# A change to a kernel

A Trainium2 kernel in raw Bass. Each change is traced through the code before it is run; then its result is given, and at the end why.

## The inputs

From the reference program:

~~~python
D_MODEL = 1024
BATCH = 1
SEQ = 256
DEPTH = 2
GRID_W = 64
CTX_LEN = 256
ROPE_BASE = 10000.0
EPS = 1e-6
N_MOD = 6
N_EVEN = (DEPTH + 1) // 2
N_ODD = DEPTH // 2
ATTN_BLK = 128
CONV_W = 4
CONV_PAD = (2, 1)
MLA_HEADS = 8
MLA_NOPE = 64
MLA_ROPE = 32
MLA_QK = MLA_NOPE + MLA_ROPE
MLA_V = 64
MLA_Q_RANK = 384
MLA_KV_RANK = 256
LRU_WIDTH = 512
LRU_BLOCKS = 8
LRU_BLOCK_DIM = LRU_WIDTH // LRU_BLOCKS
LRU_C = 8.0
AB_IN = MLA_Q_RANK + MLA_KV_RANK + MLA_ROPE + 2 * LRU_WIDTH
AB_OUT = MLA_HEADS * MLA_V + LRU_WIDTH
SWA_HEADS = 8
SWA_KV_HEADS = 2
SWA_HD = 64
WINDOW = 128
SSD_HEADS = 8
SSD_HD = 64
SSD_INNER = SSD_HEADS * SSD_HD
SSD_STATE = 128
SSD_GROUPS = 2
SSD_CHUNK = 128
SSD_CONV_DIM = SSD_INNER + 2 * SSD_GROUPS * SSD_STATE
CD_IN = SWA_HEADS * SWA_HD + 2 * SWA_KV_HEADS * SWA_HD + SSD_INNER + SSD_CONV_DIM + 2 * SSD_HEADS
CD_OUT = SWA_HEADS * SWA_HD + SSD_INNER
N_EXPERTS = 32
N_GROUPS = 4
EXPERTS_PER_GROUP = N_EXPERTS // N_GROUPS
TOP_K = 2
~~~

The reference program's inputs, by name, type and shape:

~~~text
x: float32 [1, 256, 1024]
c: float32 [1, 1024]
ctx: float32 [1, 256, 1024]
c_ctx: float32 [1024]
ada_w: float32 [2, 1024, 6144]
ada_b: float32 [2, 6144]
norm1_g: float32 [2, 1024]
norm2_g: float32 [2, 1024]
ab_w_in: float32 [1, 1024, 1696]
ab_w_out: float32 [1, 1024, 1024]
mla_q_norm_g: float32 [1, 384]
mla_w_q_up: float32 [1, 384, 768]
mla_kv_norm_g: float32 [1, 256]
mla_w_kv_up: float32 [1, 256, 1024]
mla_q_head_g: float32 [1, 96]
mla_k_head_g: float32 [1, 96]
lru_conv_w: float32 [1, 4, 512]
lru_conv_b: float32 [1, 512]
lru_w_a: float32 [1, 2, 8, 64, 64]
lru_b_a: float32 [1, 2, 512]
lru_w_x: float32 [1, 2, 8, 64, 64]
lru_b_x: float32 [1, 2, 512]
lru_lambda: float32 [1, 2, 512]
cd_w_in: float32 [1, 1024, 2320]
cd_w_out: float32 [1, 1024, 1024]
swa_q_head_g: float32 [1, 64]
swa_k_head_g: float32 [1, 64]
swa_sink: float32 [1, 8]
ssd_conv_w: float32 [1, 4, 1024]
ssd_conv_b: float32 [1, 1024]
ssd_a_log: float32 [1, 2, 8]
ssd_dt_bias: float32 [1, 2, 8]
ssd_d: float32 [1, 2, 8]
ssd_norm_g: float32 [1, 512]
router_w: float32 [1024, 32]
router_b: float32 [32]
moe_w_gate: float32 [2, 32, 1024, 512]
moe_w_up: float32 [2, 32, 1024, 512]
moe_w_down: float32 [2, 32, 512, 1024]
~~~

## The kernel

This version passes the check below. Parts that the changes do not touch are left out, as marked.

~~~python
import numpy as np
from contextlib import ExitStack
import concourse.bass as bass
from concourse import mybir
F32 = mybir.dt.float32
I32 = mybir.dt.int32
U32 = mybir.dt.uint32
ALU = mybir.AluOpType
ACT = mybir.ActivationFunctionType
AX = mybir.AxisListType
P = 128
D = 1024
KC = D // P
SEQ = 256
NT = 4
LT = SEQ // P
# ... lines 17 to 19 left out
BANK = 512
QR, KVR, RP = 384, 256, 32
NH, NOPE, QK, VD = 8, 64, 96, 64
# ... lines 23 to 27 left out
NE, NG, EPG, TOPK, DE = 32, 4, 8, 2, 512
MB = 32
# ... lines 30 to 35 left out
    def __init__(self, engine, sem):
        self.engine, self.sem, self.n = engine, sem, 0
# ... lines 38 to 54 left out
class Core:
    def __init__(self, nc, ctx, ins, outs):
        self.nc, self.ctx, self.i, self.o = nc, ctx, ins, outs
        self.n_sem, self.stage_sems = 0, []
        def sb(name, n, dt=F32, rows=P):
            return ctx.enter_context(nc.sbuf_tensor("sb_" + name, [rows, n], dt))
        self.ring = [sb("ring0", 12288), sb("ring1", 12288)]
        self.x_flat = sb("x", NT * D)
        self.h_flat = sb("h", NT * D)
        self.ht_flat = sb("ht", NT * D)
        self.scr = sb("scratch", 15360)
        self.x = cut(self.x_flat, 0, NT, D)
        self.h = cut(self.h_flat, 0, NT, D)
        self.ht = cut(self.ht_flat, 0, KC, T)
        self.ident = sb("ident", P)
        self.cols_ab = sb("cols_ab", 49)
        self.cols_cd = sb("cols_cd", 44)
        self.stat = sb("stat", 184)
        self.bound = sb("bound", 2 * NE + 2, I32, 1)
        self.slot = sb("slot", 2 * NT, U32)
        self.wsel = sb("wsel", 2 * NT)
        self.ps = [ctx.enter_context(nc.psum_tensor(f"bank{b}", [P, BANK], F32)) for b in range(8)]
        self.mod = nc.dram_tensor("mod", [2, 2 * NMOD * D], F32).ap()
        self.sorted_out = nc.dram_tensor("sorted_out", [(MAXB[0] + 1) * MB, D], F32).ap()
        self.act_chain = Chain(nc.scalar, self.sem("act_chain"))
        self.dve_chain = Chain(nc.vector, self.sem("dve_chain"))
        self.pool_chain = Chain(nc.gpsimd, self.sem("pool_chain"))
        self.stage_sems = []
# ... lines 83 to 91 left out
    def bank(self, b, *dims):
        return cut(self.ps[b], 0, *dims)
    def hold_clock(self, out, n):
        width = out.shape[1] // P
        for _ in range(n):
            self.nc.tensor.matmul(out.rearrange("p (a f) -> p a f", f=P), self.ident[:],
                                  self.ident[:].unsqueeze(1).to_broadcast([P, width, P]), start=True, stop=True, skip_group_check=True)
class Modulation:
    CH = NMOD * D // BANK
    Q = P // 32
    def __init__(self, c, segments, ring, tables, condk):
        self.c, self.segments = c, segments
        self.chunks = [(layer, ch) for layer, lo, hi in segments for ch in range(lo, hi)]
        self.n = len(self.chunks)
        self.ring = [cut(r, at, KC, BANK) for r, at in ring]
        self.scales = [a for a, (_, ch) in enumerate(self.chunks) if ch // 2 % 3 == 1]
        self.bias = tables[:, 0:self.n * P]
        self.gain = tables[:, self.n * P:(self.n + len(self.scales)) * P]
        self.n_loads = self.Q * (len(segments) + len(self.scales) // 2)
        self.condk = cut(condk, 0, KC, 32)
        self.silu = cut(c.stat, 160, 2, KC)
# ... lines 113 to 121 left out
    def load_weights(self, engine, a, done):
        layer, ch = self.chunks[a]
        w = self.c.i["ada_w"].rearrange("l (p k) m -> p l k m", k=KC)[:, layer]
        engine.dma_start(self.ring[a % len(self.ring)], w[:, :, ch * BANK:(ch + 1) * BANK]).then_inc(done, 16)
    def load_half_slot(self, engine, a, done):
        layer, ch = self.chunks[a]
# ... lines 128 to 144 left out
    def load_tables(self, engine, done):
        i, Q = self.c.i, self.Q
        for q in range(Q):
            at = 0
            for layer, lo, hi in self.segments:
                src = i["ada_b"][layer].rearrange("(ch q n) -> q ch n", q=Q, n=P)[q]
                engine.dma_start(self.rows_of(self.bias, q, at, at + hi - lo), src[lo:hi].partition_broadcast(2)).then_inc(done, 16)
                at += hi - lo
            for pair in range(len(self.scales) // 2):
                layer, ch = self.chunks[self.scales[2 * pair]]
                src = i[f"norm{ch // 6 + 1}_g"][layer].rearrange("(ch q n) -> q ch n", q=Q, n=P)[q]
                engine.dma_start(self.rows_of(self.gain, q, 2 * pair, 2 * pair + 2), src.partition_broadcast(2)).then_inc(done, 16)
    def product(self, a, bank, part=0):
        w = self.ring[a % len(self.ring)]
        for k in range(KC):
            for q in range(self.Q):
                last = self.c.nc.tensor.matmul(self.c.ps[bank][32 * q:32 * q + 32, part * P:part * P + P], self.condk[:, k, :], w[:, k, q * P:(q + 1) * P],
                                               start=k == 0, stop=k == KC - 1)
        return last
    def finish(self, a, bank, done, part=0):
        v = self.c.nc.vector
        row = self.bias[:, a * P:(a + 1) * P]
        last = v.tensor_tensor(row, self.c.ps[bank][:, part * P:part * P + P], row, ALU.add)
# ... lines 168 to 179 left out
def first_stage(c, md, first_chunk, other_chunks):
# ... lines 181 to 196 left out
    modcol, norm_cols = cut(c.scr, 12288, 2, 2, KC), c.scr[:, 12320:12320 + 3 * KC]
    shift_b, scale_b, gain = (norm_cols[:, j * KC:(j + 1) * KC] for j in range(3))
    streams = [(c.ident[:], i["ident"]), (c.x[:, 0:LT, :], i["x"].rearrange("b (t p) d -> p (b t) d", p=P)),
# ... lines 200 to 203 left out
    product, rows_out, rows_turned, shift_ready, scale_ready = (
        c.sem(x) for x in ("ada_product", "ada_rows_copied", "ada_rows_turned", "shift_columns", "scale_columns"))
    rows_copied = c.sem("columns_copied")
    W = LT * P
    ss, eps = c.stat[:, 0:NT], c.stat[:, NT:NT + 1]
    rows = cut(c.ring[0], 0, md.n, P)
    eps_set, means, roots, scaled, turned = (c.sem(x) for x in ("eps_set", "square_means", "roots_ready", "rows_scaled", "x_turned"))
# ... lines 211 to 221 left out
    with nc.Block() as block:
# ... lines 223 to 255 left out
        def _(pe):
# ... lines 257 to 264 left out
            def turn(s, b):
                for t in range(s * LT, (s + 1) * LT):
                    pe.wait_ge(scaled, t + 1)
                    for k in (2 * b, 2 * b + 1):
                        last = nc.tensor.transpose(c.bank(4 * (1 - s) + b, 2, LT, P)[:, k % 2, t % LT, :], c.h[:, t, k * P:(k + 1) * P], c.ident[:])
                last.then_inc(turned, 1)
# ... lines 271 to 330 left out
def mod_row(c, stream, layer, slot, n=1):
# ... lines 332 to 356 left out
def conv_channels(c, dst, src, m, w_cols, b_col, width, streams=2):
    nc, step = c.nc, c.dve_chain.step
    out, src = dst[:, m, :].rearrange("p (s t) -> p s t", s=2)[:, 0:streams], src[:, m, 0:streams]
# ... lines 360 to 389 left out
class MixerAB:
    def __init__(self, c):
        self.tm = cut(c.scr, 0, NT, TM)
        self.xrp = cut(c.scr, 2688, 4, 2, SEQ + 4)
        self.gr = cut(c.scr, 4768, 4, T)
        self.wq = cut(c.scr, 6816, QR // P, NH * QK)
        self.wkv = cut(c.scr, 9120, KVR // P, NH * (NOPE + VD))
        self.kt = cut(c.scr, 11168, NH, T)
        self.wg = cut(c.scr, 11168, 2, 4, P)
        self.cqt = cut(c.h_flat, 0, QR // P, T)
        self.ckvt = cut(c.h_flat, QR // P * T, KVR // P, T)
        o = (QR + KVR) // P * T
        self.qg, self.kg = c.h_flat[:, o:o + QK], c.h_flat[:, o + QK:o + 2 * QK]
        self.rope = cut(c.h_flat, o + 2 * QK, 2, LT, 2, RP // 4)
        self.rope_flat = c.h_flat[:, o + 2 * QK:o + 2 * QK + 64]
        self.turns = [cut(c.h_flat, o + 2 * QK + 64 + 128 * j, 2, 2 * LT, 2, RP // 4) for j in range(2)]
        self.kv_sum, self.rope_sum, self.gain_cols = (c.stat[:, a:a + NT] for a in (4, 16, 20))
        self.lam = c.scr[:, 15264:15272]
        self.sp = [c.scr[:, 15272 + 8 * j:15280 + 8 * j] for j in range(3)]
        self.qt = cut(c.ht_flat, 0, NH, T)
        self.wo = cut(c.ring[1], 0, KC, D)
        self.v = cut(c.ring[1], 10240, NT, NH * VD)
        self.junk = [c.ring[1][:, 8192 + t * (KVR + RP):8192 + (t + 1) * (KVR + RP)] for t in range(NT)]
        self.xc, a0, gi0, th0, b0, self.hs = (cut(c.ring[0], 2048 * j, 4, T) for j in range(6))
        a1, gi1 = (cut(c.h_flat, 2048 * j, 4, T) for j in range(2))
        th1 = cut(c.scr, 13216, 4, T)
        self.lru = [(a0, gi0, th0, b0, self.hs), (a1, gi1, th1, self.xc, th1)]
        self.work = [c.scr[:, 2688 + j * NH * QK:2688 + (j + 1) * NH * QK] for j in range(2)]
        self.sq = [c.ring[1][:, 8704 + j * NH * QK:8704 + (j + 1) * NH * QK] for j in range(2)]
        self.attn_t = cut(c.scr, 6816, 4, T)
        self.p = cut(c.scr, 2688, 4, T)
        self.pt = cut(c.h_flat, 2048, 4, 4, P)
CHUNKS_AB = [(TM, LRU), (0, QR), (TM + LRU, LRU), (QR, KVR + RP)]
def project_lru_stage(c, m, w_in, md, ada_in):
    nc, i = c.nc, c.i
    S = c.sem
    cb = c.cols_ab
    NB = 4
    units = [(0, j, m.xrp[:, j, :, 2:2 + SEQ]) for j in range(4)]
# ... lines 429 to 431 left out
    by_vector = range(4, 12)
    zeros, cleared, parts = S("zeros_ready"), S("spare_blocks_cleared"), range(NE * MB, c.sorted_out.shape[0], P)
    product, out_a, out_v = S("proj_product"), S("proj_copied_act"), S("proj_copied_dve")
# ... lines 435 to 441 left out
        S(x) for x in ("log_a_ready", "tanh_ready", "a_ready", "root_in_ready", "root_ready", "lru_gate_gelu"))
# ... lines 443 to 447 left out
    def source(u):
        dst = units[u][2]
        src = c.ps[u % NB][:, 0:int(np.prod(dst.shape[1:]))]
        return src.rearrange("p (a b) -> p a b", b=dst.shape[2]) if len(dst.shape) == 3 else src
    with nc.Block() as block:
        @block.sync
        def _(sp):
            for d in range(2):
                for g, name in enumerate(("lru_w_a", "lru_w_x")):
                    for half in range(2):
                        src = i[name][0, d].rearrange("(j two) r q -> two r j q", two=2)[half]
# ... lines 459 to 520 left out
        def _(act):
# ... lines 522 to 561 left out
            for t in range(NT):
                u = by_vector[-1] + 1 + t
                copy_out(u)
                latent, turned = (c.ps[u % NB][:, 0:KVR], c.ps[u % NB][:, KVR:KVR + RP])
# ... lines 566 to 568 left out
        def _(dve):
# ... lines 570 to 584 left out
            def scan(d):
# ... lines 586 to 590 left out
                turn = slice(None, None, -1) if d else slice(None)
# ... lines 592 to 635 left out
def mla_stage(c, m, md, ada_in, used, next_chunks):
    nc, i = c.nc, c.i
    S = c.sem
    lat_mean, lat_root, lat_norm, lat_turned, cq_t, ckv_t = (
        S(x) for x in ("latent_mean", "latent_root", "latent_normed", "latent_turned", "cq_turned_copied", "ckv_turned_copied"))
    up_squared, gains_set = S("up_squared"), S("gain_columns_set")
    up, up_out, mean_r, root_r, head_ready, head_turned, head_copied = (
        S(x) for x in ("up_product", "up_copied", "head_mean", "head_root", "head_ready", "head_turned", "head_t_copied"))
    query_turned = S("query_latent_turned")
    small_in, preset, tables_in, columns = S("mla_small_in"), S("mod_tables_preset"), S("mod_tables_in"), S("cond_columns")
# ... lines 646 to 661 left out
    with nc.Block() as block:
# ... lines 663 to 745 left out
        def _(act):
# ... lines 747 to 751 left out
            def copy_up(n):
# ... lines 753 to 763 left out
                if n >= NT:
                    for q in range(2):
                        nc.scalar.activation(m.v[:, t, q * 4 * VD:(q + 1) * 4 * VD].rearrange("p (h f) -> p h f", h=4),
                                             parts[q][:, :, NOPE:], ACT.Copy).then_inc(up_out, 1)
# ... lines 768 to 774 left out
            act.wait_ge(small_in, 16 * 7)
            for n in range(N):
# ... lines 777 to 780 left out
                for q in range(2):
                    last = nc.scalar.activation(dst_t[0:QK, 4 * q:4 * q + 4, t * P:(t + 1) * P], c.bank(q, 4, P)[0:QK, :, :], ACT.Copy,
                                                scale=m.gain_cols[0:QK, col:col + 1])
# ... lines 784 to 790 left out
        def _(dve):
            step, go, v = c.dve_chain.step, c.dve_chain.go, nc.vector
            v.tensor_scalar(lat, lat, 1.0 / KVR, EPS, ALU.mult, ALU.add).then_inc(lat_mean, 1)
            dve.wait_ge(small_in, 16 * 7)
            for which, g in enumerate((m.qg, m.kg)):
                halves = g[:, NOPE:].rearrange("p (a two f) -> p a two f", a=2, two=2)
# ... lines 797 to 845 left out
def attention_stage(c, units, q_of, k_of, v_of, scale, dst_t, p, pt, sink=None, mask=None, sp_work=None, sp_end=None, md=None, out=None, store_rows=None, ada_in=None, freed=None, norm=None):
    nc = c.nc
    n = len(units)
    pairs = n // 2
    scored, masked, nmax_r, exp_r, p_ready, turned, pt_ready, product, out_r = (
# ... lines 851 to 862 left out
    moe, ready, junk, squared_at = norm
# ... lines 864 to 868 left out
    with nc.Block() as block:
# ... lines 870 to 902 left out
        def _(pe):
# ... lines 904 to 909 left out
            def turn(u):
                pe.wait_ge(p_ready, u + 1)
                if u >= 2:
                    pe.wait_ge(pt_ready, u - 1)
                for k in keys(u):
                    last = nc.tensor.transpose(c.bank(4 + u % 2, 4, P)[:, k, :], p[:, u % 4, k * P:(k + 1) * P], c.ident[:])
                last.then_inc(turned, 1)
            def values(j):
                pe.wait_ge(pt_ready, 2 * j + 2)
                if j:
                    pe.wait_ge(out_r, j)
# ... lines 921 to 925 left out
                last.then_inc(product, 1)
            score(0)
            score(1)
            for j in range(pairs):
# ... lines 930 to 932 left out
                if j in out_after:
                    u, steps = out_after[j]
                    pe.wait_ge(out.wo_in, 16)
                    if steps.start == 0:
                        pe.wait_ge(out_r, by_tile * (u // 2 + 1))
                    if out_before(j):
                        pe.wait_ge(out_added, out_before(j))
                    if md:
                        pe.wait_ge(ada_done, sum(len(ada_after[b]) for b in ada_after if b < j))
                    out.product(u, 7, steps).then_inc(out_product, 1)
                for part, a in enumerate(ada_after.get(j, ())):
# ... lines 944 to 947 left out
                    else:
                        pe.wait_ge(ada_done, a - part)
                    pe.wait_ge(ada_in[a % len(md.ring)], 16 * (a // len(md.ring) + 1))
                    md.product(a, 7, part).then_inc(ada_product, 1)
                for u in (2 * j, 2 * j + 1):
                    if mask and j < min(out_after):
                        c.hold_clock(c.ps[7][:], 1)
# ... lines 955 to 961 stand in the diff
                h, t, k0 = units[u]
                s = u % 4
                act.wait_ge(nmax_r, u + 1)
                if u >= 4:
                    act.wait_ge(turned, u - 3)
                nc.scalar.activation(p[:, s, k0 * P:T], c.ps[s][:, k0 * P:T], ACT.Exp, bias=nm[s], scale=scale,
# ... lines 968 to 972 left out
            for u in range(n):
                act.wait_ge(turned, u + 1)
                if u >= 4:
                    act.wait_ge(product, u // 2 - 1)
                k0 = units[u][2]
                nc.scalar.activation(pt[:, u % 4, k0:NT, :], c.bank(4 + u % 2, 4, P)[:, k0:NT, :], ACT.Copy).then_inc(pt_ready, 1)
                if u + 2 < n:
                    exponential(u + 2)
                if u == squared_at:
                    for t, adds in ready:
                        act.wait_ge(out_added, adds)
                        nc.scalar.activation(junk(t), c.x[:, t, :], ACT.Square, scale=D ** -0.5, accum_out=moe.sum_sq[:, t:t + 1]).then_inc(squared, 1)
            act.wait_ge(eps_set, 1)
            act.wait_ge(squared, len(ready))
# ... lines 987 to 989 left out
        def _(dve):
# ... lines 991 to 1009 left out
            def copy_out(j):
                h, t, _ = units[2 * j]
                dve.wait_ge(product, j + 1)
                nc.vector.tensor_copy(dst_t[:, h // 2, t * P:(t + 1) * P], c.ps[6][:, 0:P]).then_inc(out_r, 1)
# ... lines 1014 to 1020 left out
            for u in range(n):
# ... lines 1022 to 1034 left out
                if u % 2:
                    for part, a in enumerate(ada_after.get(j, ())):
# ... lines 1037 to 1039 left out
                        md.finish(a, 7, ada_done, part)
                    if j in out_after:
                        if out_before(j) == 0:
                            dve.wait_ge(out.gate_in, 16 * len(out.streams))
                        dve.wait_ge(out_product, out_before(j) + 1)
                        if out_before(j):
                            dve.wait_ge(out_added, out_before(j))
                        out.add(out_after[j][0], 7, out.tmps[0]).then_inc(out_added, 1)
            copy_out(pairs - 1)
# ... lines 1049 to 1058 stand in the diff
        self.tmps = [c.scr[:, at:at + BANK] for at in tmps_at]
# ... lines 1060 to 1071 stand in the diff
        c.dve_chain.step(v.tensor_tensor(tmp, c.ps[bank][:], self.gates[t // LT][:, cols], ALU.mult))
        return v.tensor_tensor(c.x[:, t, cols], c.x[:, t, cols], tmp, ALU.add)
class MoE:
    def __init__(self, c, layer):
        self.layer = layer
        self.nt = nt = NT if layer == 0 else LT
        self.small_in = c.sem("router_in")
        self.gate_in = c.sem("expert_gate_in")
        self.cols_in = c.sem("mod_columns_in")
# ... lines 1081 to 1084 left out
        self.semaphores = [self.small_in, self.gate_in, self.cols_in, *self.gu_in, *self.down_in, *self.last_gu_in, *self.last_down_in]
# ... lines 1086 to 1088 left out
        self.rw = cut(c.scr, 0, KC, NE)
        self.rb = c.scr[:, 256:288]
        self.count = c.scr[:, 288:320]
        self.before = cut(c.scr, 320, 2, P)
# ... lines 1093 to 1107 left out
        self.key, self.place, self.back, self.ahead = (c.scr[:, 2064 + 32 * j:2096 + 32 * j] for j in range(4))
# ... lines 1109 to 1111 left out
        self.modcol = cut(c.scr, 3024 if layer else 1868, 2, 2, KC)
        self.stack = c.scr[:, 1900:1932]
        self.steps = c.scr[:, 1932:1932 + nt * P // MB]
        self.part = c.scr[:, 2448:2448 + T]
        self.pairs = cut(c.scr, 2448, 2, nt, NE)
# ... lines 1117 to 1138 left out
        self.spare_down = {RING + a: (place, c.sem(f"spare_down_in{a}")) for a, place in enumerate(places[:1 + layer])}
        self.semaphores += [done for _, done in self.spare_down.values()]
        self.pair = cut(c.scr, 4096, NT, 2, D)
        self.gate = [c.ht[:, 0:4, s * LT * P:(s + 1) * LT * P] for s in range(2)]
def output_front_stage(c, m, tiles, ahead, out, sp_work):
    nc, nt = c.nc, m.nt
    S = c.sem
    product, taken = S("out_product"), S("out_added")
    means, roots, scaled, turned, ht_ready, ht_odd, h_ready = (
        S(x) for x in ("square_means", "roots_ready", "rows_scaled", "x_turned", "ht_ready", "ht_odd", "h_ready"))
    part_logits, part_copied, logits, scored, chosen, ranked, stacked = (
        S(x) for x in ("part_logits", "part_copied", "router_logits", "router_scores", "experts_chosen", "ranks", "ident_stacked"))
# ... lines 1151 to 1154 left out
        ahead_rows, ahead_col, places = c.ps[1][:, P:P + NE], c.ps[1][0:NE, P + 64:P + 65], c.bank(1, 3, NE)
    else:
        ahead_rows, ahead_col, places = c.ps[4][:, 0:NE], c.ps[5][0:NE, 0:1], c.bank(6, 3, NE)
    streams = range(nt // LT)
# ... lines 1159 to 1168 stand in the diff
        return (4, 5) if t % LT == 0 else (6, 7)
    with nc.Block() as block:
        @block.sync
        def _(sp):
            sp_work(sp)
            sp.wait_ge(product, left)
            load_matrix(c, m, sp, 1, 1, "moe_w_gate")
            if m.layer == 0:
                load_matrix(c, m, sp, 1, 1, "moe_w_up")
                sp.wait_ge(taken, left)
                load_gate_up(c, m, sp, 2, 2)
            else:
                sp.wait_ge(taken, left)
                load_matrix(c, m, sp, 2, 2, "moe_w_down")
            sp.wait_ge(part_logits, len(streams))
# ... lines 1184 to 1186 left out
        def _(act):
            def root(t):
                if t >= first_tile:
                    act.wait_ge(taken, 2 * (t - first_tile) + 2)
                nc.scalar.activation(c.h[:, t, :], c.x[:, t, :], ACT.Square, scale=D ** -0.5, accum_out=ss[:, t:t + 1]).then_inc(means, 1)
                act.wait_ge(means, t - ahead + 1)
                nc.scalar.activation(ss[:, t:t + 1], ss[:, t:t + 1], ACT.Sqrt, bias=m.eps).then_inc(roots, 1)
            def evict(s, banks):
# ... lines 1195 to 1213 stand in the diff
                act.wait_ge(rows_back, t + 1)
                for half in range(2):
                    last = nc.scalar.activation(c.h[:, t, half * BANK:(half + 1) * BANK], c.ps[back_banks(t)[half]][:], ACT.Copy)
                last.then_inc(h_ready, 1)
        @block.tensor
        def _(pe):
            def turn(t):
# ... lines 1221 to 1265 stand in the diff
                for t in range(s * LT, (s + 1) * LT):
                    last = nc.tensor.matmul(c.bank(1, 16, NE)[:, t, :], m.part[:, t * P:(t + 1) * P], m.stack, start=True, stop=True)
            last.then_inc(logits, 1)
            for t in tiles:
                if t >= LT:
                    pe.wait_ge(h_ready, t - LT + 1)
                for k in range(KC):
                    last = nc.tensor.transpose(c.bank(back_banks(t)[k // 4], 4, P)[:, k % 4, :], c.ht[:, k, t * P:(t + 1) * P], c.ident[:])
# ... lines 1274 to 1277 left out
            else:
                c.hold_clock(c.ps[0][:], 2)
# ... lines 1280 to 1297 left out
            nc.tensor.matmul(ahead_col, m.ahead[0:NE, :], m.before[0:NE, 1, 0:1], start=True, stop=True).then_inc(load_ranks, 1)
# ... lines 1299 to 1306 left out
            if early < nt:
                c.hold_clock(spare[:, 0:2 * P], 1)
# ... lines 1309 to 1311 left out
            m.first_end = pe.value_load(c.bound[0:1, 1:2], min_val=1, max_val=MAXB[m.layer])
        @block.vector
        def _(dve):
            step, go, wait, v = c.dve_chain.step, c.dve_chain.go, c.dve_chain.wait, nc.vector
            def scale(t):
                if t >= ahead:
                    dve.wait_ge(roots, t - ahead + 1)
                step(v.reciprocal(ss[:, t:t + 1], ss[:, t:t + 1]))
                v.tensor_scalar(c.h[:, t, :], c.x[:, t, :], ss[:, t:t + 1], None, ALU.mult).then_inc(scaled, 1)
# ... lines 1321 to 1326 stand in the diff
            go(v.memset(m.oh_and_none[:, nt, :], 0.0))
            go(v.tensor_scalar(m.steps, m.count[:, 0:nt * P // MB], float(MB), None, ALU.mult))
            wait()
            step(v.memset(m.steps[:, 0:1], -1.0))
            step(v.tensor_scalar(m.prior, m.count, -1.0, None, ALU.mult))
            for e, key in enumerate((3.0 * BIGKEY, -2.0 * BIGKEY, 2.0 * BIGKEY, -BIGKEY, BIGKEY)[0:RING + len(m.spare_down)]):
                go(v.memset(m.prior[:, e:e + 1], key))
            wait()
            for row, col in ((m.prior, m.prior_col), (m.count, m.e_col)):
                step(v.tensor_tensor(m.spare[0:NE, :], row[0:NE, :], c.ident[0:NE, 0:NE], ALU.mult))
                step(v.tensor_reduce(col[0:NE], m.spare[0:NE, :], AX.X, ALU.add))
            if m.summed:
# ... lines 1339 to 1364 stand in the diff
                for g in range(NG):
                    go(v.max(m.top[:, t, g, :], m.bi[:, t, g * EPG:(g + 1) * EPG]))
            wait()
            step(v.tensor_tensor(m.gs[:, 0:nt, 0:NG], m.top[:, 0:nt, :, 0], m.top[:, 0:nt, :, 1], ALU.add))
# ... lines 1369 to 1406 left out
            v.tensor_scalar(m.ahead[0:NE, :], m.key[0:NE, :], m.key_col[0:NE], None, ALU.is_lt).then_inc(compared, 1)
# ... lines 1408 to 1432 left out
def load_matrix(c, m, sp, e, j, name):
    at = slice(e, e + 1) if isinstance(e, int) else bass.ds(e, 1)
    if name == "moe_w_down":
        dst, src, done = m.down[j], c.i[name].rearrange("l e (p k) n -> l p e (k n)", k=DE // P), m.down_in[j]
    else:
        dst, src, done = m.gu[j][:, int(name == "moe_w_up")], c.i[name].rearrange("l e (p k) n -> l p e (k n)", k=KC), m.gu_in[j]
    sp.dma_start(dst.rearrange("p k n -> p (k n)"), src[m.layer][:, at, :].rearrange("p e n -> p (e n)")).then_inc(done, 16)
def load_half(c, m, sp, e, j, name, half, done):
# ... lines 1441 to 1443 left out
    src = c.i[name].rearrange("l e (p k) n -> l p e (k n)", k=k)[m.layer][:, at, half * k // 2 * n:(half + 1) * k // 2 * n]
    sp.dma_start(dst[:, half * k // 2:(half + 1) * k // 2, :].rearrange("p k n -> p (k n)"), src.rearrange("p e n -> p (e n)")).then_inc(done, 16)
# ... lines 1446 to 1448 left out
def load_spare_down(c, m, sp, e):
    src = c.i["moe_w_down"].rearrange("l e (p k) n -> l e p (k n)", k=DE // P)[m.layer, e]
    place, done = m.spare_down[e]
    for half in range(2):
# ... lines 1453 to 1457 left out
        sp.dma_start(dst, src[:, lo * D:hi * D]).then_inc(done, 16)
# ... lines 1459 to 1464 left out
def load_tables(c, m, sp):
    at = (m.layer * NMOD + 3) * D
    for s in range(m.nt // LT):
        sp.dma_start(m.modcol[:, s], c.mod[s, at:at + 2 * D].rearrange("(a p k) -> p a k", a=2, k=KC)).then_inc(m.cols_in, 16)
    load_router(c, m, sp)
    if m.summed:
        for q in range(CB):
            at = (m.layer * NMOD + 5) * D + q * (D // CB)
            sp.dma_start(m.gate_rows[MB * q:MB * q + MB, :], c.mod[0, at:at + D // CB].partition_broadcast(MB)).then_inc(m.gate_in, 16)
def load_router(c, m, sp):
    sp.dma_start(m.rw, c.i["router_w"].rearrange("(p k) e -> p k e", k=KC)).then_inc(m.small_in, 16)
    sp.dma_start(m.rb, c.i["router_b"].partition_broadcast(P)).then_inc(m.small_in, 16)
    sp.dma_start(m.count, c.i["count"]).then_inc(m.small_in, 16)
    sp.dma_start(m.before, c.i["before"].rearrange("p (a b) -> p a b", a=2)).then_inc(m.small_in, 16)
# ... lines 1479 to 1488 left out
    step, v, nt = c.dve_chain.step, c.nc.vector, m.nt
# ... lines 1490 to 1497 left out
def experts_stage(c, m, used=()):
    nc, nt = c.nc, m.nt
    S = c.sem
    gathered, xt_ready, gu_first, gu_product, silu_r, hm_ready, hmt_ready, y_product, y_copied = (
        S(x) for x in ("rows_gathered", "rows_turned", "gate_up_first_half", "gate_up_product", "silu_ready", "hidden_ready", "hidden_turned",
                       "down_product", "block_out_copied"))
# ... lines 1504 to 1678 left out
def experts_sum_stage(c, m, out):
    nc, nt = c.nc, m.nt
    S = c.sem
    gathered, xt_ready, gu_first, gu_product, silu_r, hm_ready, hmt_ready, y_product = (
        S(x) for x in ("rows_gathered", "rows_turned", "gate_up_first_half", "gate_up_product", "silu_ready", "hidden_ready", "hidden_turned", "down_product"))
# ... lines 1684 to 1696 left out
    with nc.Block() as block:
# ... lines 1698 to 1831 left out
        def _(dve):
            v = nc.vector
            W = nt * P
# ... lines 1835 to 1886 left out
class MixerCD:
    def __init__(self, c):
        self.q = cut(c.scr, 0, LT, SWA)
        self.kv = cut(c.scr, 1024, NT, 2 * KVH * HD)
        self.z = cut(c.scr, 2048, 4, SEQ)
        self.dt = cut(c.scr, 3072, NT, 2 * SH)
        self.xbp = cut(c.scr, 3200, 8, 2, SEQ + 4)
        self.qt = cut(c.scr, 7360, NH // 2, SEQ)
        self.kt = cut(c.scr, 9408, KVH, T)
        self.y_t = cut(c.scr, 10432, 4, SEQ)
        self.tri = cut(c.scr, 11456, 4, 2 * P)
        self.y, self.sq = (cut(c.ring[1], at, 4, SEQ) for at in (9216, 10240))
        self.root = c.ring[1][:, 11264:11264 + SEQ]
        self.ones, self.eps, self.d_col = c.scr[:, 14912:15040], c.scr[:, 15040:15041], c.scr[:, 15041:15045]
        o = 13504
        self.qg, self.kg = c.scr[:, o:o + HD], c.scr[:, o + HD:o + 2 * HD]
        self.rope_flat = c.scr[:, o + 128:o + 256]
        self.rope = cut(c.scr, o + 128, 2, LT, 2, HD // 4)
        self.sink = c.scr[:, o + 256:o + 264]
        self.alog, self.bias = c.scr[:, o + 272:o + 288], c.scr[:, o + 288:o + 304]
        self.d2 = cut(c.scr, o + 304, 2, SH)
        self.d2_flat = c.scr[:, o + 304:o + 304 + 2 * SH]
        self.ng = c.scr[:, o + 320:o + 320 + SI]
        o += 320 + SI
        self.a, self.kb = cut(c.scr, o, NT, 2 * SH), cut(c.scr, o + 64, NT, 2 * SH)
        self.sp = [cut(c.scr, o + 128 + 64 * j, NT, 2 * SH) for j in range(3)]
        self.far = cut(c.scr, o + 320, LT, P)
        self.u = cut(c.h_flat, 0, 8, T)
        self.xs = cut(c.ring[0], 0, NT, SI)
        self.xdt = cut(c.ring[0], 2048, 2, NT, SI)
        self.cb = cut(c.ring[0], 6144, 2, 2, NT, SEQ)
        self.b_t = cut(c.ring[0], 7680, 2, LT, P)
        self.state = [cut(c.ring[0], 8704 + 1024 * d, 2, SH // 2, HD) for d in range(2)]
        self.to_end, self.dt_end = self.sp[1][:, 0:LT, :], self.sp[2][:, 0:LT, :]
        places = ((c.ring[0], 10240), (c.ring[0], 11264), (c.scr, 12480), (c.ring[1], 8192), (c.scr, 3200), (c.scr, 4224))
        self.e = [cut(r, at, NT, SEQ) for r, at in places]
        self.diagonal = [cut(r, at, 2, SEQ + P)[:, :, 0:P] for r, at in places]
        self.wo = cut(c.ring[1], 0, KC, D)
        self.p = cut(c.h_flat, 0, 4, T)
        self.pt = cut(c.ht_flat, 1024, 4, 4, P)
        self.attn_t = cut(c.ht_flat, 0, 4, SEQ)
        self.work = c.ring[0][:, 6144:6144 + LT * SI]
def load_cd_chunk(c, sp, w_in, ch):
    n = sum(cols for _, cols in CHUNKS_CD[ch])
    w = cut(c.ring[1], (ch % 3) * KC * BANK, KC, n)
    src, at = c.i["cd_w_in"].rearrange("o (p k) n -> p (o k) n", k=KC), 0
# ... lines 1933 to 1935 left out
def combine_project_ssd_stage(c, mo, m, prefetch, w_in, load_wo, used):
    nc, i = c.nc, c.i
    S = c.sem
    QUERY, XBC, GATE = 4, 6, 14
    TILE_ORDER = (0, 1, QUERY, 2, 3, QUERY + 1)
    tiles, streams = range(NT), range(NT // LT)
    W = LT * P
    sum_sq, norm_eps = c.stat[:, 0:NT], c.stat[:, NT:NT + 1]
    modcol = cut(c.scr, 2 * D, 2, 2, KC)
    gathered, weighed, added = [S(f"rows_gathered{t}") for t in tiles], S("first_rows_weighed"), S("rows_added")
    cols_in, eps_set, means, roots, scaled, turned, act_evicted, dve_evicted = (
        S(x) for x in ("mod_columns_in", "eps_set", "square_means", "roots_ready", "rows_scaled", "x_turned", "ht_even", "ht_odd"))
    units = [(0, t) for t in range(NT)] + [(1, t) for t in range(LT)] + [(2 + j // 4, j) for j in range(8)] + [(4, j) for j in range(4)]
    weights_in = [32, 16, 16, 48, 32]
    steps_in, side = S("ssd_steps_in"), S("cd_small_in")
    product, out_v, out_a, pads = S("proj_product"), S("proj_copied_dve"), S("proj_copied_act"), S("pads_zeroed")
    conv_r, u_ready, dt_e, dt_exp, a_exp, a_ready = S("conv_ready"), S("u_ready"), S("dt_ready"), S("dt_exp"), S("a_exp"), S("a_ready")
    xs_turned, xs_copied, cum_r, gram, gram_out, row_r, e_in, e_exp, m_ready, y_part, y_done = (
        S(x) for x in ("xs_turned", "xs_copied", "cumulated", "cb_product", "cb_masked", "row_broadcast", "exponent_ready", "decay_ready",
                       "mixer_ready", "pair_done", "y_done"))
    y_mean, y_root, y_sq, consts = S("y_mean"), S("y_root"), S("y_squares"), S("ones_set")
    kb_ready, to_end_ready, xdt_end, b_turned, b_copied, state_product, state_out, c_ready = (
        S(x) for x in ("kb_ready", "decay_to_end", "inputs_to_end", "b_turned", "b_copied", "state_product", "state_copied", "c_scaled"))
# ... lines 1959 to 1961 left out
        S(x) for x in ("head_mean", "head_root", "head_ready", "head_turned", "head_t_copied", "queries_copied"))
# ... lines 1963 to 1993 left out
    with nc.Block() as block:
# ... lines 1995 to 2202 left out
        def _(act):
# ... lines 2204 to 2224 left out
            def evict(s):
                for b in (0, 2):
                    act.wait_ge(turned, 4 * s + b + 1)
                    for k in (2 * b, 2 * b + 1):
                        last = nc.scalar.activation(c.ht[:, k, s * W:(s + 1) * W], c.bank(4 + b, 2, W)[:, k % 2, :], ACT.Identity,
                                                    bias=modcol[:, s, 0, k:k + 1], scale=modcol[:, s, 1, k:k + 1])
                    last.then_inc(act_evicted, 1)
# ... lines 2232 to 2267 left out
            def copy_heads(b):
                act.wait_ge(head_turned, b + 1)
                src = c.bank(5, 4, P)
                if b < 2:
                    dst = m.kt[:, :, 2 * b * P:(2 * b + 2) * P].rearrange("p h (t n) -> p t h n", t=2)
                    src = src.rearrange("p (t h) n -> p t h n", t=2)
# ... lines 2274 to 2293 left out
        def _(dve):
# ... lines 2295 to 2300 left out
            def add(t):
                y0 = mo.pair[:, t, 0, :]
                y0_k = y0.rearrange("p (k n) -> p k n", n=LT * P)
                step(v.tensor_tensor(y0_k, y0_k, mo.gate[t // LT], ALU.mult))
                v.tensor_tensor(c.x[:, t, :], c.x[:, t, :], y0, ALU.add).then_inc(added, 1)
            def scale(s):
                of_stream = sum_sq[:, s * LT:(s + 1) * LT]
                dve.wait_ge(roots, s + 1)
                step(v.reciprocal(of_stream, of_stream))
                for t in range(s * LT, (s + 1) * LT):
                    v.tensor_scalar(c.h[:, t, :], c.x[:, t, :], sum_sq[:, t:t + 1], None, ALU.mult).then_inc(scaled, 1)
            def evict(s):
                for b in (1, 3):
                    dve.wait_ge(turned, 4 * s + b + 1)
                    for k in (2 * b, 2 * b + 1):
                        last = v.tensor_scalar(c.ht[:, k, s * W:(s + 1) * W], c.bank(4 + b, 2, W)[:, k % 2, :],
                                               modcol[:, s, 1, k:k + 1], modcol[:, s, 0, k:k + 1], ALU.mult, ALU.add)
                    last.then_inc(dve_evicted, 1)
            v.memset(norm_eps, EPS).then_inc(eps_set, 1)
            dve.wait_ge(mo.gate_in, 16 * len(streams))
# ... lines 2321 to 2327 left out
            dve.wait_ge(cols_in, 16 * len(streams))
# ... lines 2329 to 2333 left out
            for u in range(NT):
                dve.wait_ge(product, done(u))
# ... lines 2336 to 2350 left out
            pairs = m.d2[:, 0, :].rearrange("p (j half) -> p half j", half=2)
# ... lines 2352 to 2455 left out
def program(nc, ins, outs):
    with ExitStack() as ctx:
# ... lines 2458 to 2460 left out
        late = Modulation(c, [(0, 4, Modulation.CH), (1, 0, 2)], [(c.ring[1], KC * BANK)] + [(c.ring[0], j * KC * BANK) for j in (1, 0, 2)],
                          c.ring[1][:, 0:3584], c.ring[1][:, 3584:KC * BANK])
        last = Modulation(c, [(1, 2, Modulation.CH)], [(c.ring[0], j * KC * BANK) for j in (0, 2, 1)],
                          c.ring[1][:, 8192:9984], c.ring[1][:, 9984:10240])
        everyone = range(NT)
# ... lines 2466 to 2477 left out
        last_in = [c.sem(f"last_ada_w_in{j}") for j in range(3)]
        store_rows = mla_stage(c, m, late, late_in, used, [lambda sp, a=a: last.load_weights(sp, a, last_in[a]) for a in range(3)])
        wo_in = c.sem("ab_wo_in")
# ... lines 2481 to 2487 stand in the diff
                        norm=(mo, [(0, 2), (1, 4)], lambda t: c.h[:, t, :], len(units) - 3))
        def first_weights(sp):
            load_matrix(c, mo, sp, 2, 2, "moe_w_down")
            load_matrix(c, mo, sp, 1, 1, "moe_w_down")
        used = c.done_semaphores([*mo.semaphores, wo_in, out.gate_in])
        output_front_stage(c, mo, everyone, 2, out, first_weights)
# ... lines 2494 to 2500 left out
        wo_in = c.sem("cd_wo_in")
        def load_wo(sp):
            sp.dma_start(m.wo, ins["cd_w_out"].rearrange("o (k p) n -> p (o k) n", p=P)).then_inc(wo_in, 16)
        combine_project_ssd_stage(c, done_moe, m, first_chunks, w_in, load_wo, c.done_semaphores([*w_in, wo_in, *mo.semaphores]))
        def loads(sp):
            load_expert(c, mo, sp, 0, 0)
            load_matrix(c, mo, sp, 1, 1, "moe_w_down")
            load_matrix(c, mo, sp, 2, 2, "moe_w_gate")
# ... lines 2509 to 2515 stand in the diff
        attention_stage(c, units, lambda h, t: m.qt[half_of(h), h // 2, t * P:(t + 1) * P], lambda h: m.kt[half_of(h), h // (NH // KVH), :],
                        lambda h, k: m.kv[:, k, KVH * HD + h // (NH // KVH) * HD:KVH * HD + (h // (NH // KVH) + 1) * HD],
                        HD ** -0.5, m.attn_t, m.p, m.pt, sink=m.sink, mask=lambda t: (1 - t, m.far[:, t, :]), sp_work=loads, out=out,
                        freed=(4, lambda sp: load_matrix(c, mo, sp, 1, 1, "moe_w_up")),
                        norm=(mo, [(0, 6)], lambda t: c.ht_flat[:, 3072:3072 + D], len(units) - 1))
# ... lines 2521 to 2550 left out
def kernel(**inputs):
# ... lines 2552 to 2556 left out
    ins = {k[3:]: nc.dram_tensor(k, v.shape, mybir.dt.from_np(v.dtype), kind="ExternalInput").ap() for k, v in arrays.items()}
    outs = {"out": nc.dram_tensor("out_latents", [1, SEQ, D], F32, kind="ExternalOutput").ap()}
    program(nc, ins, outs)
    return run_bass_kernel_spmd(nc, [arrays], core_ids=[0]).results[0]["out_latents"]
~~~

## The check

Each version is built for the chip and then run in the instruction-level simulator with its race detector on. The run must end, and the outputs must be finite and agree with the reference within bounds. A version can fail by a data race, a semaphore race, a deadlock, NaN or inf, wrong values, a read of memory that it has not written, or a refusal by the build. The simulator fills memory that was never written with NaN and refuses most reads of bytes that still belong to an earlier tile.

## Change 1, to the kernel above

~~~diff
--- before.py
+++ after.py
@@ -955,7 +955,13 @@
                     turn(u)
                 if j:
                     values(j - 1)
+            pe.wait_ge(out_r, pairs - 2)
+            for b, u in enumerate(out.left):
+                out.product(u, out.left_bank(b), out.left_first, stop=False)
             values(pairs - 1)
+            pe.wait_ge(out_r, pairs - 1)
+            for b, u in enumerate(out.left):
+                out.product(u, out.left_bank(b), [2], start=False, stop=False)
         @block.scalar
         def _(act):
             def exponential(u):
@@ -1049,10 +1055,10 @@
 RING = 3
 YB = 4
 class Output:
-    def __init__(self, c, layer, tiles, after, left, wo, halves, gates_at, tmps_at, wo_in):
+    def __init__(self, c, layer, tiles, after, left, left_first, wo, halves, gates_at, tmps_at, wo_in):
         self.c, self.layer, self.wo, self.halves, self.wo_in = c, layer, wo, halves, wo_in
         self.units = [(t, q) for t in tiles for q in range(2)]
-        self.after, self.left = after, left
+        self.after, self.left, self.left_first = after, left, left_first
         self.gate_in = c.sem("out_gate_in")
         self.streams = sorted({t // LT for t in tiles})
         self.gates = [c.scr[:, gates_at + s * D:gates_at + (s + 1) * D] for s in self.streams]
@@ -1060,12 +1066,14 @@
     def load_gates(self, engine):
         for s in self.streams:
             engine.dma_start(self.gates[s], mod_row(self.c, s, self.layer, 2)).then_inc(self.gate_in, 16)
-    def product(self, u, bank, steps):
+    def product(self, u, bank, steps, start=True, stop=True):
         t, q = self.units[u]
         for k in steps:
             src = self.halves[k // 4][:, k % 4, t * P:(t + 1) * P]
-            last = self.c.nc.tensor.matmul(self.c.ps[bank][:], src, self.wo[:, k, q * BANK:(q + 1) * BANK], start=k == steps[0], stop=k == steps[-1])
+            last = self.c.nc.tensor.matmul(self.c.ps[bank][:], src, self.wo[:, k, q * BANK:(q + 1) * BANK], start=start and k == steps[0], stop=stop and k == steps[-1])
         return last
+    def left_bank(self, n):
+        return 1 + n
     def add(self, u, bank, tmp):
         (t, q), c, v = self.units[u], self.c, self.c.nc.vector
         cols = slice(q * BANK, (q + 1) * BANK)
@@ -1159,10 +1167,14 @@
     last_stream = nt // LT - 1
     ss, rest = m.sum_sq, [t for t in tiles if t >= ahead]
     W = LT * P
-    left_units = [out.units[u] for u, _ in out.left]
+    left_units = [out.units[u] for u in out.left]
     last_tile, first_tile, left = nt - 1, left_units[0][0], len(out.left)
     def spread(ap, n):
         return ap.unsqueeze(len(ap.shape)).to_broadcast([*ap.shape, n])
+    by_act, by_vector = (((0, 1, 2), (0, 2)), ((3,), (1, 3))) if last_stream else (((0, 2),), ((1, 3),))
+    part_banks, spare_bank = ((4, 5), c.ps[0][:]) if last_stream else ((0,), c.ps[3][:])
+    def turn_bank(s, b):
+        return b if s else 4 + b
     def back_banks(t):
         if m.summed:
             return ((6, 7), (2, 3))[t]
@@ -1195,19 +1207,18 @@
                 for b in banks:
                     act.wait_ge(turned, 4 * s + b + 1)
                     for k in (2 * b, 2 * b + 1):
-                        last = nc.scalar.activation(c.ht[:, k, s * W:(s + 1) * W], c.bank(4 + b, 2, W)[:, k % 2, :], ACT.Identity,
+                        last = nc.scalar.activation(c.ht[:, k, s * W:(s + 1) * W], c.bank(turn_bank(s, b), 2, W)[:, k % 2, :], ACT.Identity,
                                                     bias=m.modcol[:, s, 0, k:k + 1], scale=m.modcol[:, s, 1, k:k + 1])
                     last.then_inc(ht_ready, 1)
             act.wait_ge(m.cols_in, 16 * len(streams))
             for t in rest:
                 root(t)
-                if t == LT:
-                    evict(0, range(4))
             nc.scalar.activation(m.loaded, m.eps, ACT.Sigmoid)
-            evict(last_stream, (0, 2))
+            for s in streams:
+                evict(s, by_act[s])
             for s in streams:
                 act.wait_ge(part_logits, s + 1)
-                nc.scalar.activation(m.part[:, s * W:(s + 1) * W], c.ps[3 * s][:, 0:W], ACT.Copy).then_inc(part_copied, 1)
+                nc.scalar.activation(m.part[:, s * W:(s + 1) * W], c.ps[part_banks[s]][:, 0:W], ACT.Copy).then_inc(part_copied, 1)
             act.wait_ge(logits, 1)
             nc.scalar.activation(m.sc[:, 0:nt, :], c.bank(1, 16, NE)[:, 0:nt, :], ACT.Sigmoid).then_inc(scored, 1)
             for t in tiles:
@@ -1221,45 +1232,37 @@
                 s = t // LT
                 pe.wait_ge(scaled, t + 1)
                 for b in range(4):
-                    if s > 0 and t % LT == 0:
-                        pe.wait_ge(ht_ready, 4 * (s - 1) + b + 1)
                     for k in (2 * b, 2 * b + 1):
-                        last = nc.tensor.transpose(c.bank(4 + b, 2, LT, P)[:, k % 2, t % LT, :], c.h[:, t, k::KC], c.ident[:])
+                        last = nc.tensor.transpose(c.bank(turn_bank(s, b), 2, LT, P)[:, k % 2, t % LT, :], c.h[:, t, k::KC], c.ident[:])
                     if t % LT == LT - 1:
                         last.then_inc(turned, 1)
             def part_product(s):
-                if s == last_stream:
-                    pe.wait_ge(ht_ready, 4 * s + 2)
-                    pe.wait_ge(ht_odd, 2)
-                else:
-                    pe.wait_ge(ht_ready, 4 * s + 4)
+                pe.wait_ge(ht_ready, sum(len(by_act[r]) for r in range(s + 1)))
+                pe.wait_ge(ht_odd, sum(len(by_vector[r]) for r in range(s + 1)))
                 for i in range(KC // CB):
                     for q in range(CB):
                         k = q * (KC // CB) + i
-                        last = nc.tensor.matmul(c.ps[3 * s][MB * q:MB * q + MB, 0:W], m.rw[:, k, :], c.ht[:, k, s * W:(s + 1) * W],
+                        last = nc.tensor.matmul(c.ps[part_banks[s]][MB * q:MB * q + MB, 0:W], m.rw[:, k, :], c.ht[:, k, s * W:(s + 1) * W],
                                                 start=i == 0, stop=i == KC // CB - 1)
                 last.then_inc(part_logits, 1)
             def begin_sums(t):
                 for half in range(2):
                     nc.tensor.matmul(m.sum_banks[t][half][:], c.ident[:], c.x[:, t, half * BANK:(half + 1) * BANK], start=True, stop=False,
                                      skip_group_check=True)
-            for n, (t, q) in enumerate(left_units):
-                out.product(out.left[n][0], (n + 1) % 4, out.left[n][1]).then_inc(product, 1)
-                if n == (0 if last_stream else left - 1):
-                    for ready in range(min(LT, first_tile)):
-                        turn(ready)
-                if q and t > first_tile:
-                    turn(t - 1)
+            for n, u in enumerate(out.left):
+                out.product(u, out.left_bank(n), [3], start=False).then_inc(product, 1)
+            for t in range(min(LT, first_tile)):
+                turn(t)
+            if last_stream:
+                pe.wait_ge(taken, left)
             for t in range(LT, first_tile):
                 turn(t)
             pe.wait_ge(m.small_in, 64)
-            for s in range(last_stream):
+            c.hold_clock(spare_bank, 1 if last_stream else 2)
+            turn(last_tile)
+            c.hold_clock(spare_bank, 1)
+            for s in streams:
                 part_product(s)
-            c.hold_clock(c.ps[3][:], 1 if last_stream else 2)
-            turn(last_tile)
-            pe.wait_ge(taken, left)
-            c.hold_clock(c.ps[3][:], 1)
-            part_product(last_stream)
             pe.wait_ge(stacked, 1)
             for s in streams:
                 pe.wait_ge(part_copied, s + 1)
@@ -1321,6 +1324,25 @@
             for t in range(ahead):
                 scale(t)
             v.tensor_reduce(m.stack, c.ident[:].rearrange("p (q e) -> p e q", e=MB), AX.X, ALU.add).then_inc(stacked, 1)
+            def add(n):
+                dve.wait_ge(product, n + 1)
+                if n:
+                    dve.wait_ge(taken, n)
+                out.add(out.left[n], out.left_bank(n), out.tmps[1]).then_inc(taken, 1)
+            dve.wait_ge(out.gate_in, 16 * len(streams))
+            for t in range(ahead, first_tile):
+                scale(t)
+            for n in range(left):
+                add(n)
+            scale(last_tile)
+            dve.wait_ge(m.cols_in, 16 * len(streams))
+            for s in streams:
+                for b in by_vector[s]:
+                    dve.wait_ge(turned, 4 * s + b + 1)
+                    for k in (2 * b, 2 * b + 1):
+                        last = v.tensor_scalar(c.ht[:, k, s * W:(s + 1) * W], c.bank(turn_bank(s, b), 2, W)[:, k % 2, :],
+                                               m.modcol[:, s, 1, k:k + 1], m.modcol[:, s, 0, k:k + 1], ALU.mult, ALU.add)
+                    last.then_inc(ht_odd, 1)
             dve.wait_ge(m.small_in, 64)
             go(v.memset(m.gs[:, :, :], -BIG))
             go(v.memset(m.zero, 0.0))
@@ -1339,26 +1361,6 @@
                 step(v.tensor_tensor(m.match[:, 0:P].rearrange("p (q e) -> p q e", e=MB), c.ident[:].rearrange("p (q e) -> p q e", e=MB),
                                      m.count.unsqueeze(1).to_broadcast([P, CB, MB]), ALU.mult))
                 step(v.tensor_reduce(m.slot_col, m.match[:, 0:P], AX.X, ALU.add))
-            def add(n):
-                dve.wait_ge(product, n + 1)
-                if n:
-                    dve.wait_ge(taken, n)
-                out.add(out.left[n][0], (n + 1) % 4, out.tmps[1]).then_inc(taken, 1)
-            dve.wait_ge(out.gate_in, 16 * len(streams))
-            for t in range(ahead, first_tile):
-                scale(t)
-            for n, (t, q) in enumerate(left_units):
-                add(n)
-                if q == 0 and t > first_tile:
-                    scale(t - 1)
-            scale(last_tile)
-            dve.wait_ge(m.cols_in, 16 * len(streams))
-            for b in (1, 3):
-                dve.wait_ge(turned, 4 * last_stream + b + 1)
-                for k in (2 * b, 2 * b + 1):
-                    last = v.tensor_scalar(c.ht[:, k, last_stream * W:nt * P], c.bank(4 + b, 2, W)[:, k % 2, :],
-                                           m.modcol[:, last_stream, 1, k:k + 1], m.modcol[:, last_stream, 0, k:k + 1], ALU.mult, ALU.add)
-                last.then_inc(ht_odd, 1)
             dve.wait_ge(scored, 1)
             step(v.tensor_tensor(m.bi[:, 0:nt, :], m.sc[:, 0:nt, :], m.rb.unsqueeze(1).to_broadcast([P, nt, NE]), ALU.add))
             for t in range(nt):
@@ -2481,7 +2483,7 @@
         def loads(sp):
             sp.dma_start(m.wo, ins["ab_w_out"].rearrange("o (k p) n -> p (o k) n", p=P)).then_inc(wo_in, 16)
         after = {NH // 2 * (u // 2 + 1) + 2 + u % 2: (u, range(KC)) for u in range(2 * (NT - 1))}
-        out = Output(c, 0, everyone, after, [(u, range(KC)) for u in range(2 * (NT - 1), 2 * NT)], m.wo, (m.attn_t, m.gr), 9120, (1344, 3072), wo_in)
+        out = Output(c, 0, everyone, after, range(2 * (NT - 1), 2 * NT), [4, 5, 6, 7, 0, 1], m.wo, (m.attn_t, m.gr), 9120, (1344, 3072), wo_in)
         units = [(h, t, 0 if t < LT else LT) for t in everyone for h in range(NH)]
         attention_stage(c, units, lambda h, t: m.qt[0:QK, h, t * P:(t + 1) * P], lambda h: m.kt[0:QK, h, :],
                         lambda h, k: m.v[:, k, h * VD:(h + 1) * VD], QK ** -0.5, m.attn_t, m.p, m.pt, sp_work=loads, sp_end=lambda sp: load_expert(c, mo, sp, 0, 0), md=last, out=out, store_rows=store_rows, ada_in=last_in,
@@ -2509,7 +2511,7 @@
             load_spare_down(c, mo, sp, RING + 1)
         attn_half, scan_half = range(4), range(4, KC)
         after = {0: (2, scan_half), 1: (3, scan_half), 2: (0, scan_half), 3: (1, scan_half), 5: (0, attn_half), 6: (1, attn_half)}
-        out = Output(c, 1, range(LT), after, [(2, attn_half), (3, attn_half)], m.wo, (m.attn_t, m.y_t), 11456, (12480, 12480), wo_in)
+        out = Output(c, 1, range(LT), after, [2, 3], [0, 1], m.wo, (m.attn_t, m.y_t), 11456, (12480, 12480), wo_in)
         units = [(h, t, 0) for t in range(LT) for h in range(NH)]
         def half_of(h):
             return slice(h % 2 * HD, (h % 2 + 1) * HD)
~~~

### Trace

1. The hunks, in order.
   - Attention PE tail: waits on `out_r`, then partial `out.product` calls into banks `left_bank(b)` with `left_first`, then step `[2]` after `values(pairs - 1)`.
   - `Output.__init__`: gains `left_first`.
   - `Output.product`: gains `start` and `stop`; `left_bank(n)` returns 1 + n, so banks 1 and 2.
   - Front stage head: `by_act`, `by_vector`, `part_banks`, `spare_bank`, `turn_bank`.
   - Front ACT: `evict` uses `turn_bank`, runs per stream, and the partial-logit copies read `part_banks`.
   - Front PE: the turn order changes, a wait on `taken` is added, and part products and `hold_clock` target new banks.
   - Front DVE: the `add` block moves up and evictions for each stream are added.
   - The two `Output(...)` calls in `program`: new arguments.

2. Attention tail, layer 0. `units` is 4 tiles by 8 heads, so n = 32 and `pairs` = 16. `left` is range(6, 8), giving (t, q) = (3, 0) and (3, 1). The first wait is `out_r` at least 14. `copy_out(j)` increments `out_r` once per pair, and pairs 12 to 15 are tile 3. At 14, pairs 12 and 13 have filled `attn_t[:, 0]` and `[:, 1]`, which are steps 0 and 1. Steps 4 to 7 come from `m.gr` at scratch 4768 to 6816, clear of `m.p` at 2688 to 4736. At `out_r` 15, step 2 is ready. Step 3 is left to the next stage, after `copy_out(15)`. Each of the eight steps is added once. Layer 1 has 16 units and 8 pairs; waits of 6 and 7 cover steps 0, 1 and then 2 for tile 1. The sums are complete.

3. Are banks 1 and 2 still being read as score banks? Unit u scores into `c.ps[u % 4]`; in layer 0 units 29 and 30 own banks 1 and 2. The exponential reads that bank and the p it writes must be ready before `turn(u)`, which has `pe.wait_ge(p_ready, u + 1)`. The loop reaches `turn(n - 1)` with a wait for p_ready n before the tail. `values` writes bank 6 and turns use banks 4 and 5, so bank 1 and 2 stay untouched until the next stage. Line `pe.wait_ge(p_ready, u + 1)` closes this. The added waits create no cycle either: `values(pairs - 2)` and `values(pairs - 1)` already demand 14 and 15.

4. Accumulation flags. First call: `start=True` at k = 4 (layer 0) or 0 (layer 1), `stop=False`. Second: `start=False, stop=False`. Third, in the front stage: `[3], start=False`, stop at k = 3. By the Trainium skill's PSUM page the `first_mm` matmul clears the bits over the bank, and the later ones add; no other start lands in banks 1 or 2 in between. The sums hold.

5. Front PE, layer 0: `nt` = 4, `last_stream` = 1, `first_tile` = `last_tile` = 3, `left` = 2, ahead 2. Products go to banks 1 and 2, with `product` reaching 2. `turn(0)` and `turn(1)` write banks 4 to 7 through `4 + b`; `turned` reaches 4. Then `pe.wait_ge(taken, left)` waits for both adds. DVE does `scale(0)`, `scale(1)`, `scale(2)` after roots 1, then adds 0 and 1, then `scale(3)` after roots 2. ACT's `root(3)` waits for taken 2, which the adds supply. No engine waits, directly or through the others, on a later one of its own signals, so no deadlock.

6. `turn(2)` has s = 1, so `turn_bank(1, b)` is b: banks 0 to 3. Banks 1 and 2 were read by the adds, closed by the `taken` wait. For b = 0 it writes `c.bank(0, 2, LT, P)[:, k % 2, 0, :]`, bank 0 columns 0 to 127 and 256 to 383, for k = 0 and 1. `turn(3)` later writes columns 128 to 255 and 384 to 511.

7. What does `spare_bank` name here? `part_banks, spare_bank = ((4, 5), c.ps[0][:]) if last_stream else ((0,), c.ps[3][:])` gives bank 0 in layer 0. `hold_clock` writes `out` with width 512 / 128 = 4, the whole bank, with `start=True`. So is bank 0 spare at that point? The PE order is `turn(2)`, wait `small_in` 64, `hold_clock(spare_bank, 1)`, `turn(3)`, `hold_clock(spare_bank, 1)`. The first hold overwrites tile 2's transposes for k = 0 and 1 with copies of the identity. The second overwrites tile 3's as well. The values of stream 1 in bank 0 are lost.

8. Is the second hold ordered against the reader? `turn(3)` at b = 0 performs `last.then_inc(turned, 1)`, bringing `turned` to 5. ACT's `evict(1, by_act[1])` with `by_act[1]` = (0, 2) waits `turned` 4 + 0 + 1 = 5, then reads `c.bank(turn_bank(1, 0), 2, W)`, bank 0, twice. The PE issues the second hold with no wait on `ht_ready` before it; that wait stands only inside `part_product`, which comes after. Thus a full-bank TensorE write to bank 0 and ScalarE reads of bank 0 have nothing between them. The skill's PSUM page states that TensorE writing and ScalarE reading the same bank and quadrant at once is a `PSUM_COLLISION`, and that the hardware does not stall. ACT may reach the read after `evict(0)`, before or after the hold; no semaphore decides. This is a race on every schedule in the ordering sense, even where the times do not overlap.

9. Remaining places, layer 0. `part_product(0)` waits for ht_ready 3 and ht_odd 1, all four evictions of stream 0, before writing bank 4. `part_product(1)` waits for 5 and 3 before writing bank 5. The ACT copies read banks 4 and 5 after `part_logits` 1 and 2. Logits in bank 1 come after `part_copied`, and stream 1's bank 1 eviction by DVE is covered by ht_odd 3. These agree.

10. Layer 1: `last_stream` = 0, turns use banks 4 to 7, the spare is bank 3, and partial logits go to bank 0. Bank 3 has no reader in the printed front-stage lines at that point, and `turn(1)` waits for `scaled` 2, which DVE issues after both adds, so bank 1 is free before the logits. The shared bank appears only in layer 0. The moved DVE setup is on the same engine as the adds; `tmps[1]` at 3072 to 3584 in layer 0 lies above `modcol` at 1868. Some of the setup's tensor offsets are on left-out lines.

11. Weighing: the waits and sums in the attention tail hold, and no cycle was found. Bank 0 is named both as the landing bank of stream 1's transposes and as the clock-holding bank. That destroys data (wrong router inputs) and leaves the second hold unordered with ScalarE's read. The race detector should report the unordered PSUM access in layer 0, before outputs can be compared, so a data race is the forecast, with wrong values behind it.

Verdict before the run: it fails with a data race (chance of passing: 3 in 100).

### Result

The version failed with a data race.

~~~text
PsumBankConflict: PSUM bank conflict (core 0): Activation READ(bank0) and the earlier PE WRITE(bank0) both use PSUM bank 0, partitions 0-31, and nothing orders them: the earlier instruction is PE instruction #1418 and engine Activation is only synchronized with PE instructions through #1411.
Prior Instruction I-3423 :  PE Matmult out=[dt.float32@bank0_set:[[512, 128], [1, 512]]] in=[dt.float32@sb_ident_set:[[128, 128], [0, 4], [1, 128]], dt.float32@sb_ident_set:[[128, 128], [1, 128]]] start_tensor_calc=True stop_tensor_calc=True tile_size=(128, 128) tile_position=(0, 0) 
Current Instruction I-3357 : ACT Activation wait:S[x_turned_122]>=5 out=[dt.float32@sb_ht_set+256:[[4096, 128], [1, 256]]] in=[dt.float32@bank0_set:[[512, 128], [1, 256]], dt.float32@sb_scratch_set+1884:[[15360, 128], [1, 1]], dt.float32@sb_scratch_set+1892:[[15360, 128], [1, 1]], 0] func=ActivationFunctionType.Identity 
~~~

## Trying a fix

Step 8 found this: Activation I-3357, released by `x_turned_122` at 5, reads bank 0 while PE #1418, I-3423, is the second hold, seven instructions after #1411. Step 7 gives the overwriting. Bank 4 serves once `ht_ready` reaches 1, since `part_product(0)` restarts it anyway.

~~~diff
--- before.py
+++ after.py
@@ -1173,5 +1173,5 @@
         return ap.unsqueeze(len(ap.shape)).to_broadcast([*ap.shape, n])
     by_act, by_vector = (((0, 1, 2), (0, 2)), ((3,), (1, 3))) if last_stream else (((0, 2),), ((1, 3),))
-    part_banks, spare_bank = ((4, 5), c.ps[0][:]) if last_stream else ((0,), c.ps[3][:])
+    part_banks, spare_bank = ((4, 5), c.ps[4][:]) if last_stream else ((0,), c.ps[3][:])
     def turn_bank(s, b):
         return b if s else 4 + b
@@ -1259,4 +1259,6 @@
                 turn(t)
             pe.wait_ge(m.small_in, 64)
+            if last_stream:
+                pe.wait_ge(ht_ready, 1)
             c.hold_clock(spare_bank, 1 if last_stream else 2)
             turn(last_tile)
~~~

ACT's first `ht_ready` increment follows its reads of bank 4, so neither hold meets a reader, and bank 0 keeps its transposes. The new wait depends on `taken` 2, `turned` 1 and `cols_in`, none of which needs `turn(3)`, so it adds no cycle. `part_product(0)` overwrites the held values with `start=True`. The remaining risk is a hidden fault in left-out lines, such as setup tensors that share scratch with the moved adds. Chance of passing: 82 in 100.

The patched version passed the check.

The run confirms that waiting for `ht_ready` 1 and holding on bank 4 clears the reported race and brings no other failure; the patched version was not run on a chip. The forecast's "overwrites the held values" is too wide: `part_product(0)` writes 256 of 512 columns, and the copy reads only those. The patch cures the fault but gives up starting `turn(3)` before ScalarE's first eviction. Bank 5 after `ht_ready` 2 would also do.

## Why change 1 failed

The deciding rule, from the message and the PSUM page, is that accesses by two engines to one bank and quadrant must be ordered.

The removed code was safe: both streams turned into `4 + b`, the hold used `c.ps[3][:]`, and `part_product` wrote that bank only later on the same queue.

A chip would be harmed: by the code the first hold always overwrites tile 2's transposes for k = 0 and 1, and an actual overlap raises `PSUM_COLLISION` and corrupts reads (not run).

The trace in hindsight. The forecast was right, and step 8 decided it. Step 1 calls the PE's wait on `taken` added; the diff moves it from after `turn(last_tile)` to before `turn(2)` and keeps it only in layer 0. Step 7's loss of tile 3's columns needs the second hold to come before ScalarE's read, which step 8 leaves open; tile 2's are lost on every schedule. Step 10's claim that `turn(1)` in layer 1 follows both adds depends on `ahead`, whose layer 1 call is left out; the wait on `ht_odd` orders the adds before the logits in any case. The overwriting of step 7 is gone from the patched version too, where neither layer 0 hold writes bank 0. No run shows the wrong values, because the checker stopped first.

To carry over. When a change moves transposes or products to other PSUM banks, list every dummy clock-holding matmul by bank and its place on the PE queue, and check that none overwrites data in the bank that has still to be evicted, and that semaphores order each against every other engine's access to that bank and quadrant.
